# A change to a kernel

A Trainium2 kernel in raw Bass. Each change is traced through the code before it is run; then its result is given, and at the end why.

## The inputs

From the reference program:

~~~python
D_MODEL = 2048
BATCH = 1
SEQ = 256
DEPTH = 1
DEC_BATCH = 8
DEC_SEQ = 8
PAST_LEN = 2048
PAGE_SIZE = 128
HEAD_DIM = 128
CONV_WIDTH = (D_MODEL * 3) // 8
POOL_WIDTH = D_MODEL // 4
CHUNK_WIDTH = D_MODEL - CONV_WIDTH - POOL_WIDTH
CONV_K = 3
CHUNK = 128
N_CHUNK_HEADS = CHUNK_WIDTH // HEAD_DIM
POOL_WINDOWS = (2, 4, 8, 16)
N_POOL_GROUPS = len(POOL_WINDOWS)
POOL_GROUP_DIM = POOL_WIDTH // N_POOL_GROUPS
POOL_BUF = max(POOL_WINDOWS) - 1
IN_WIDTH = 3 * CONV_WIDTH + 2 * CHUNK_WIDTH + POOL_WIDTH
N_EXPERT_GROUPS = 4
EXPERTS_PER_GROUP = 4
N_EXPERTS = N_EXPERT_GROUPS * EXPERTS_PER_GROUP
TOP_K_EXPERT = 2
D_EXPERT = D_MODEL // 4
ALPHA = (2 * DEPTH) ** 0.25
BETA = (8 * DEPTH) ** -0.25
LN_EPS = 1e-5
kernel_name = "hybrid_conv_chunkmlp_pool_hmoe_step"
_drawn_inputs = setup_inputs
def setup_inputs(seed: int = 0) -> dict:
    key = jax.random.key(seed)
    ks = jax.random.split(key, 26)
    f = jnp.float32
    nrm = lambda k, s: jax.random.normal(k, s, f)
    return {
        "x_prompt": nrm(ks[0], (BATCH, SEQ, D_MODEL)),
        "x_sample": nrm(ks[1], (DEC_BATCH, DEC_SEQ, D_MODEL)),
        "state_conv": nrm(ks[2], (DEPTH, DEC_BATCH, CONV_K - 1, CONV_WIDTH)),
        "state_pool": nrm(ks[3], (DEPTH, DEC_BATCH, POOL_BUF, POOL_WIDTH)),
        "w_in": nrm(ks[4], (DEPTH, D_MODEL, IN_WIDTH)) * D_MODEL ** -0.5,
        "conv_w": nrm(ks[5], (DEPTH, CONV_K, CONV_WIDTH)) * CONV_K ** -0.5,
        "sgu_ln_g": 1.0 + 0.1 * nrm(ks[6], (DEPTH, CHUNK_WIDTH)),
        "sgu_ln_b": 0.01 * nrm(ks[7], (DEPTH, CHUNK_WIDTH)),
        "sgu_w": nrm(ks[8], (DEPTH, N_CHUNK_HEADS, CHUNK, CHUNK)) * CHUNK ** -0.5,
        "sgu_b": 1.0 + 0.1 * nrm(ks[9], (DEPTH, N_CHUNK_HEADS, CHUNK)),
        "pool_w": nrm(ks[10], (DEPTH, N_POOL_GROUPS, POOL_GROUP_DIM, POOL_GROUP_DIM)) * POOL_GROUP_DIM ** -0.5,
        "pool_scale": 1.0 + 0.1 * nrm(ks[11], (DEPTH, POOL_WIDTH)),
        "w_out": nrm(ks[12], (DEPTH, D_MODEL, D_MODEL)) * (D_MODEL ** -0.5 * BETA),
        "ln1_g": 1.0 + 0.1 * nrm(ks[13], (DEPTH, D_MODEL)),
        "ln1_b": 0.01 * nrm(ks[14], (DEPTH, D_MODEL)),
        "router_group_w": nrm(ks[15], (DEPTH, D_MODEL, N_EXPERT_GROUPS)) * D_MODEL ** -0.5,
        "router_group_b": 0.01 * nrm(ks[16], (DEPTH, N_EXPERT_GROUPS)),
        "router_expert_w": nrm(ks[17], (DEPTH, D_MODEL, N_EXPERTS)) * D_MODEL ** -0.5,
        "router_expert_b": 0.01 * nrm(ks[18], (DEPTH, N_EXPERTS)),
        "expert_w_gate": nrm(ks[19], (DEPTH, N_EXPERTS, D_MODEL, D_EXPERT)) * D_MODEL ** -0.5,
        "expert_w_up": nrm(ks[20], (DEPTH, N_EXPERTS, D_MODEL, D_EXPERT)) * D_MODEL ** -0.5,
        "expert_w_down": nrm(ks[21], (DEPTH, N_EXPERTS, D_EXPERT, D_MODEL)) * (D_EXPERT ** -0.5 * BETA),
        "ln2_g": 1.0 + 0.1 * nrm(ks[22], (DEPTH, D_MODEL)),
        "ln2_b": 0.01 * nrm(ks[23], (DEPTH, D_MODEL)),
    }
def setup_inputs(seed=0):
    import zlib
    import numpy as np
    out = dict(_drawn_inputs(seed))
    spreads = {}
    factors = {'sgu_ln_b': 5.804,
     'ln1_b': 3.563,
     'router_group_b': 8.0,
     'router_expert_b': 14.886,
     'ln2_b': 5.779}
    for name, (base, spread) in spreads.items():
        noise = np.random.default_rng([zlib.crc32(name.encode()), seed]).standard_normal(out[name].shape)
        drawn = base * np.exp(spread * noise) if base else spread * noise
        out[name] = __import__('jax').numpy.asarray(drawn.astype(out[name].dtype))
    for name, factor in factors.items():
        out[name] = (out[name] * factor).astype(out[name].dtype)
    return out
~~~

## The kernel

This version passes the check below. Parts that the changes do not touch are left out, as marked.

~~~python
import concourse.bass as bass
from concourse import mybir
FP32 = mybir.dt.float32
F32R = mybir.dt.float32r
INT32 = mybir.dt.int32
ALU = mybir.AluOpType
ACT = mybir.ActivationFunctionType
AXX = mybir.AxisListType.X
P = 128
ALPHA = 2 ** 0.25
EPS = 1e-5
class Tally:
    def __init__(self, sem):
        self.sem, self.value, self.base, self.per = sem, 0, 0, None
    def inc(self, instruction):
        instruction.then_inc(self.sem, 1)
        self.value = self.value + 1
        self.base += 1
        return self.value
    def enter(self, turn, per):
        self.start, self.per = self.base, per
        self.value = self.base + turn * per
    def leave(self, turns):
        assert self.base - self.start == self.per, (self.base - self.start, self.per)
        self.base = self.value = self.start + self.per * turns
def hybrid_trunk_kernel(nc, x_prompt, x_sample, state_conv, state_pool, w_in, conv_w, sgu_ln_g,
# ... lines 27 to 30 left out
    D = x_prompt.shape[2]
    SEQ = x_prompt.shape[1]
    NB, NT = x_sample.shape[0:2]
    NTOK = SEQ + NB * NT
    TILES = [(0, P), (P, P), (SEQ, NTOK - SEQ)]
    KT = D // P
    CONV = state_conv.shape[3]
    POOL = state_pool.shape[3]
    CHW = D - CONV - POOL
    CT, HT, PT = CONV // P, CHW // P, POOL // P
    PBUF = state_pool.shape[2]
    NG, NE = rg_w.shape[2], re_w.shape[2]
    EG = NE // NG
    F = w_gate.shape[3]
    FT = F // P
    GW = 2 * P
    CK = 8
    CH = CK * GW
    RING = 3
    G_P, G_V, G_U, G_H, G_C, G_B, G_O = 0, 2, 5, 8, 11, 14, 17
    G_END = G_O + D // GW
# ... lines 52 to 58 left out
    USE = {name: n for n, name in enumerate(uses)}
    USE_O = len(uses)
    USE_R = USE_O + 2 * (G_END - G_O)
    uses = ["bias"] + [f"r{i}{q}" for i in range(3) for q in range(4)] + ["lgT", "lg", "pos"]
    USE.update({name: USE_R + n for n, name in enumerate(uses)})
    C = 64
    ROUNDS = -(-NTOK // C)
    STEPS = ROUNDS * NE
    HD = D // 2
    HK = KT // 2
    FH = F // 2
    PAIRS = 4
    USES = PAIRS + FT
    BIG = 4096.0
    KB = 1024
    base = (nc.sbuf_base + 63) // 64 * 64
    def at(name, offset, shape, dt=FP32):
        return nc.alloc_sbuf_tensor_at(name, shape, dt, offset=base + offset, align_bytes=4)
    RAW0 = 0
    RING_HI = RAW0 + 6 * 8 * KB
    RING_LO = RING_HI + 24 * KB
    TOK0 = RING_LO + 24 * KB
    XA = TOK0 + 24 * KB
    XT_B = KT * NTOK * 4
    YT_HI0, YT_LO0 = XA + 2 * XT_B, XA + 3 * XT_B
    MISC = XA + 4 * XT_B
# ... lines 85 to 89 left out
    w_lo = [at(f"w_lo{s}", RING_LO + s * 8 * KB, [P, CH], F32R) for s in range(RING)]
    tok = at("tok", TOK0, [P, 3, D])
    brow = at("brow", TOK0, [P, 3, D])[64:65, 2, 0:HT * P].rearrange("p (h c) -> p h c", h=HT)
    xT_hi = at("xT_hi", XA, [P, KT, NTOK], F32R)
# ... lines 94 to 96 left out
    ROW = NTOK * 4
    T0 = RAW0 + 24 * KB
    ZW = 2 + SEQ + NB * (2 + NT)
    PW = PBUF + SEQ + NB * (PBUF + NT)
# ... lines 101 to 131 left out
    CO = MISC + PT * ROW
    ident = at("ident", CO, [P, P])
    before = at("before", CO + 512, [P, P])
# ... lines 135 to 150 left out
    rbias_all = at("rbias_all", XA + 48384, [1, NG + NE])
    yout = at("yout", XA + 16 * KB, [P, HD])
    onehot = at("onehot", XA + 54 * KB, [P, 3, 2, C])
    xg = at("xg", XA + 56 * KB, [P, HD])
    xgT = at("xgT", XA + 60 * KB, [P, HK, 2, C])
    aT = at("aT", XA + 64 * KB, [P, FT // 2, 2, C])
    silu = at("silu", XA + 65 * KB, [P, FH])
# ... lines 158 to 160 left out
    def little(name, shape, dt=FP32):
        n = 4
        for d in shape[1:]:
            n *= d
        t = at(name, small[0], shape, dt)
        small[0] += n
        assert small[0] <= CO
        return t
# ... lines 169 to 177 left out
    LG = NG + 1
# ... lines 179 to 195 left out
    ps = nc.alloc_psum_tensor("ps", [P, 8, 512], FP32)
    S = nc.alloc_semaphore
# ... lines 198 to 227 left out
    xg_ready = [S(f"xg_ready{i}") for i in range(3)]
    x1_ready = [S(f"x1_ready{i}") for i in range(3)]
    x1_stored = S("x1_stored")
    lgT_pad, lgT_ready, logits_ready = S("lgT_pad"), S("lgT_ready"), S("logits_ready")
# ... lines 232 to 236 left out
    xg_zero = S("xg_zero")
    gathered, scattered = S("gathered"), S("scattered")
    silu_ready, a_ready = S("silu_ready"), S("a_ready")
    aT_full, aT_ready = S("aT_full"), S("aT_ready")
    xgT_full, xgT_ready = S("xgT_full"), S("xgT_ready")
    lane_ready = S("lane_ready")
    y_read, yout_free = S("y_read"), S("yout_free")
# ... lines 244 to 253 left out
    x1_dram = nc.dram_tensor("x1_rows", (NTOK, D), FP32).ap()
    sum_dram = nc.dram_tensor("sum_rows", (NTOK, D), FP32).ap()
    x1_halves = x1_dram.rearrange("n (h d) -> (n h) d", h=2)
    sum_halves = sum_dram.rearrange("n (h d) -> (n h) d", h=2)
    def tb(n):
        return n % 2, n // 2 + 1
    def wait_read(eng, *names):
        for name in names:
            b, full = tb(USE[name])
            eng.wait_ge(tb_free[b], full)
    def wait_group_read(eng, g):
        eng.wait_ge(pair_free[g % 3], g // 3 + 1)
    win_v = w_in[0].rearrange("(p t) n -> p t n", t=KT)
    wout_v = w_out[0].rearrange("(j p) n -> p j n", p=P)
    COL_P, COL_V = 3 * CONV + 2 * CHW, 3 * CONV + CHW
    x_tiles = [x_prompt[0, 0:P, :], x_prompt[0, P:SEQ, :], x_sample.rearrange("b t d -> (b t) d")]
    HALF_O = (1, 0)
    def wait_alone(eng, sem, value, turns):
        eng.wait_ge(sem, value)
        eng.sem_inc(turns, 1)
# ... lines 274 to 291 left out
    def sp_program(sp):
        def load_x(i):
            m = TILES[i][1]
            sp.dma_start(tok[0:m, i, :], x_tiles[i]).then_inc(x_in[i], 16)
        load_x(0)
        load_x(1)
# ... lines 298 to 317 left out
        def out_chunk(c, k, h, col):
            wait_alone(sp, lo_ready, c - RING + 1, sp_turns)
            sp.dma_start(raw[k][:, :].rearrange("p (t n) -> p t n", t=CK),
                         wout_v[:, CK * h:CK * h + CK, col]).then_inc(raw_full[k], 16)
# ... lines 322 to 370 left out
    def pe_mixer(pe):
        def bank_of(n, add=0):
            b, full = tb(n)
            if n >= 2:
                pe.wait_ge(tb_free[b], full - 1 + add)
            return b, ps[:, TB0 + b, :]
        pe.wait_ge(pool_const, 6)
        for i, (t0, m) in enumerate(TILES):
            pe.wait_ge(x_in[i], 16)
            for q in range(4):
                b, bank = bank_of(USE[f"x{i}{q}"])
                for t in range(4):
                    last = pe.transpose(bank[:, P * t:P * t + m], tok[0:m, i, 4 * q + t::KT],
                                        ident[0:m, 0:m])
                last.then_inc(tb_full[b], 1)
        X, Y = (xT_hi, xT_lo), (yT_hi, yT_lo)
# ... lines 387 to 432 left out
        wait_group_read(pe, G_V + 2)
        for i, (t0, m) in enumerate(TILES):
            for q, heads in enumerate((range(0, 4), range(4, HT))):
                b, bank = bank_of(USE[f"v{i}{q}"])
                for h in heads:
                    last = pe.transpose(bank[0:m, P * (h % 4):P * (h % 4) + P], vT[:, h, t0:t0 + m],
                                        ident[:, :])
                last.then_inc(tb_full[b], 1)
# ... lines 441 to 491 left out
    def split_hi(act, c, turn=0, per=0):
        k = c % 3
        act.wait_ge(raw_full[k], 16 * (c // 3 + 1) + turn * (16 * per // 3))
        if c >= RING:
            act.wait_ge(w_used, c - RING + 1 + turn * per)
        act.activation(w_hi[k][:, :], raw[k][:, :], ACT.Copy).then_inc(hi_ready, 1)
    def split_lo(dve, c, turn=0, per=0):
        k = c % 3
        dve.wait_ge(hi_ready, c + 1 + turn * per)
        dve.tensor_tensor(w_lo[k][:, :], raw[k][:, :], w_hi[k][:, :].bitcast(FP32), ALU.subtract)\
           .then_inc(lo_ready, 1)
    def act_mixer(act):
        def copy_use(name, out, in_of):
            b, full = tb(USE[name])
            act.wait_ge(tb_full[b], full)
            act.activation(out, in_of(ps[:, TB0 + b, :]), ACT.Copy).then_inc(tb_free[b], 1)
        def copy_group(g, out):
            pair = g % 3
            act.wait_ge(w_used, 2 * g + 2)
            act.activation(out, ps[:, 2 * pair:2 * pair + 2, 0:NTOK], ACT.Copy)\
               .then_inc(pair_free[pair], 1)
        def y_hi(first, n):
            act.activation(yT_hi[:, first:first + n, :], tmp[:, 0:n, :], ACT.Copy).then_inc(yhi_ready, 1)
        for i, (t0, m) in enumerate(TILES):
            for q in range(4):
                if (i, q) == (1, 2):
                    split_hi(act, 0)
                b, full = tb(USE[f"x{i}{q}"])
                act.wait_ge(tb_full[b], full)
                act.activation(xT_hi[:, 4 * q:4 * q + 4, t0:t0 + m],
                               ps[:, TB0 + b, :].rearrange("p (t c) -> p t c", t=4)[:, :, 0:m],
                               ACT.Copy).then_inc(xhi_ready, 1)
        def sample_new(g2, width, hist):
            return g2.rearrange("p j (b t) -> p j b t", b=NB)[:, :, :, hist:hist + NT]
        for g in range(G_O + 1):
# ... lines 527 to 529 left out
            if g in (1, 2):
# ... lines 531 to 539 left out
                for f in range(2):
                    out = pext[:, 2 * k + f, PBUF + SEQ:PW].rearrange("p (b t) -> p b t", b=NB)
                    last = act.activation(out[:, :, PBUF:PBUF + NT],
                                          ps[:, 2 * k + f, SEQ:NTOK].rearrange("p (b t) -> p b t", b=NB),
                                          ACT.Copy)
                    last.then_inc(pair_free[k] if f else act_step, 1)
            if g == 2:
                copy_use("par", parT[:, :], lambda bank: bank[:, 0:3 * CT + PT])
                for j in range(PT):
# ... lines 549 to 551 left out
                    act.activation(out[:, :, 0:PBUF],
                                   ps[:, TB0 + b, P * j:P * j + NB * PBUF].rearrange("p (b t) -> p b t", b=NB),
                                   ACT.Copy).then_inc(tb_free[b] if j == PT - 1 else act_step, 1)
                copy_use("sconv", zstate[:, :, :],
                         lambda bank: bank[:, 0:CT * 2 * NB].rearrange("p (j c) -> p j c", j=CT))
# ... lines 557 to 576 left out
            if g == 6:
                for i, (t0, m) in enumerate(TILES):
                    copy_use(f"v{i}0", vtok[0:m, i, 0:4 * P], lambda bank: bank[0:m, :])
                    copy_use(f"v{i}1", vtok[0:m, i, 4 * P:CHW], lambda bank: bank[0:m, 0:CHW - 4 * P])
# ... lines 581 to 613 left out
        def copy_out_group(k, turn=0):
            g = G_O + k
            pair = g % 3
            act.wait_ge(w_used, 2 * g + 2 + 6 * turn)
            if k >= 3 or not isinstance(turn, int):
                b, full = tb(USE_O + 2 * k + 1)
                act.wait_ge(tb_full[b], full - 3 + 3 * turn)
            act.activation(mixT[k % 3][:, :, :], ps[:, 2 * pair:2 * pair + 2, 0:NTOK], ACT.Copy)\
               .then_inc(pair_free[pair], 1)
# ... lines 623 to 633 left out
    def dve_mixer(dve):
        steps = Tally(dve_step)
        def link(instruction):
            dve.wait_ge(dve_step, steps.inc(instruction))
        def y_lo(first, n, count):
            dve.wait_ge(yhi_ready, count)
            dve.tensor_tensor(yT_lo[:, first:first + n, :], tmp[:, 0:n, :],
                              yT_hi[:, first:first + n, :].bitcast(FP32), ALU.subtract)\
               .then_inc(ylo_ready, 1)
            dve.wait_ge(ylo_ready, count)
        def norm_scale():
            dve.tensor_scalar(vstd[:, :], vmv[:, :, 1], EPS, None, ALU.add).then_inc(var_ready, 1)
# ... lines 646 to 648 left out
        link(dve.reciprocal(rcount[:, :], rcount[:, :]))
        for i, (t0, m) in enumerate(TILES):
            for q in range(4):
                if (i, q) == (1, 2):
                    split_lo(dve, 0)
                b, full = tb(USE[f"x{i}{q}"])
                dve.wait_ge(xhi_ready, 4 * i + q + 1)
                dve.tensor_tensor(xT_lo[:, 4 * q:4 * q + 4, t0:t0 + m],
                                  ps[:, TB0 + b, :].rearrange("p (t c) -> p t c", t=4)[:, :, 0:m],
                                  xT_hi[:, 4 * q:4 * q + 4, t0:t0 + m].bitcast(FP32), ALU.subtract)\
                   .then_inc(tb_free[b], 1)
        def samples(t, j, hist):
            return t[:, j, hist + SEQ:].rearrange("p (b t) -> p b t", b=NB)
        def new(t):
            return t[:, SEQ:NTOK].rearrange("p (b t) -> p b t", b=NB)
        for g in range(G_O + 2):
# ... lines 665 to 667 left out
            if g == 2:
# ... lines 669 to 672 left out
                for n, dst in enumerate((sum_a, sum_b, sum_a, sum_b)):
# ... lines 674 to 690 left out
                    if n < PT - 1:
                        link(last)
                    else:
                        last.then_inc(diff_ready, 1)
                    src = dst
# ... lines 696 to 704 left out
            if g == 6:
                dve.wait_ge(gb_in, 32)
                for i, (t0, m) in enumerate(TILES):
                    wait_read(dve, f"v{i}0", f"v{i}1")
                    for q in range(2):
# ... lines 710 to 713 left out
                link(dve.reciprocal(vrstd[:, :], vrstd[:, :]))
                for i, (t0, m) in enumerate(TILES):
                    link(dve.scalar_tensor_tensor(out=vtok[0:m, i, :], in0=vtok[0:m, i, :],
                                                  scalar=vmv[0:m, i, 0:1], in1=sg_g[0:m, :],
# ... lines 718 to 775 left out
        def residual(k, turn=0):
            n = USE_O + 2 * k
            col = slice(GW * k, GW * (k + 1)) if isinstance(turn, int) else \
                bass.ds(turn * (3 * GW) + GW * k, GW)
            b, full = tb(n)
            dve.wait_ge(tb_full[b], full + 3 * turn)
            dve.scalar_tensor_tensor(out=tok[:, 0:2, col], in0=tok[:, 0:2, col], scalar=ALPHA,
                                     in1=ps[:, TB0 + b, :].rearrange("p (i c) -> p i c", i=2),
                                     op0=ALU.mult, op1=ALU.add).then_inc(tb_free[b], 1)
            b2, full2 = tb(n + 1)
            dve.wait_ge(tb_full[b2], full2 + 3 * turn)
            dve.scalar_tensor_tensor(out=tok[0:64, 2, col], in0=tok[0:64, 2, col], scalar=ALPHA,
                                     in1=ps[0:64, TB0 + b2, 0:GW], op0=ALU.mult, op1=ALU.add)\
               .then_inc(tb_free[b2], 1)
            dve.wait_ge(tb_free[b], full + 3 * turn)
            dve.wait_ge(tb_free[b2], full2 + 3 * turn)
            kk = k if isinstance(turn, int) else 3 * turn + k
            for i, (t0, m) in enumerate(TILES):
                out = xstats[0:m, i, bass.ds(kk, 1), :].rearrange("p a b -> p (a b)") \
                    if not isinstance(turn, int) else xstats[0:m, i, kk, :]
                steps.inc(dve.bn_stats(out, tok[0:m, i, col]))
        with dve.Fori(0, 2) as s:
            steps.enter(s, 9)
# ... lines 799 to 815 left out
        dve.wait_ge(dve_step, steps.value)
        for i, (t0, m) in enumerate(TILES):
            link(dve.bn_aggr(vmv[0:m, i, :], xstats[0:m, i, :, :].rearrange("p a b -> p (a b)")))
        norm_scale()
# ... lines 820 to 824 left out
    def each_expert(eng, r, step):
        with eng.Fori(0, NE - 1) as e:
            step(r * NE + e, e, False)
        step(r * NE + NE - 1, NE - 1, True)
    def each_round(eng, one_round):
        one_round(0)
        eng.wait_ge(facts_ready, 1)
        most = eng.value_load(fullest[0:1, 0:1], min_val=0, max_val=NTOK)
        with eng.If(most > C):
            with eng.Fori(1, ROUNDS) as r:
                with eng.If(most > r * C):
                    one_round(r)
    gate_v = w_gate[0].rearrange("e (h p c) f -> p e h c f", h=2, c=HK)
    up_v = w_up[0].rearrange("e (h p c) f -> p e h c f", h=2, c=HK)
    down_v = w_down[0].rearrange("e (j p) d -> p e j d", p=P)
    def sp_expert(sp, n, e, first):
        one = bass.ds(e, 1)
        for j in range(PAIRS):
            if not first:
                wait_alone(sp, ring_used, j + 1 - USES + n * USES, sp_turns)
            elif j == 1:
# ... lines 846 to 850 left out
                  .then_inc(gu_full[j], 16)
        for f in range(FT):
            if not first:
                wait_alone(sp, ring_used, PAIRS + f + 1 - USES + n * USES, sp_turns)
            sp.dma_start(down_w[f][:, :].rearrange("p (j d) -> p j d", j=1),
                         down_v[:, one, f, :].rearrange("p e d -> p e d")).then_inc(down_full[f], 16)
    def sp_experts(sp):
        sp.wait_ge(ylo_ready, 7)
        sp.wait_ge(small_out, 16 * (4 + NB))
        sp_expert(sp, 0, 0, True)
        with sp.Fori(1, NE) as e:
            sp_expert(sp, e, e, False)
        sp.wait_ge(facts_ready, 1)
        most = sp.value_load(fullest[0:1, 0:1], min_val=0, max_val=NTOK)
        with sp.If(most > C):
            with sp.Fori(1, ROUNDS) as r:
                with sp.If(most > r * C):
                    with sp.Fori(0, NE) as e:
                        sp_expert(sp, r * NE + e, e, False)
    def sp_finish(sp):
        sp.dma_start(lng[:, :], ln2_g[0:1, :].to_broadcast([P, D])).then_inc(ln2_in, 16)
        sp.dma_start(lnb[:, :], ln2_b[0:1, :].to_broadcast([P, D])).then_inc(ln2_in, 16)
        sp.wait_ge(experts_done, 1)
        for i, (t0, m) in enumerate(TILES):
            for h in range(2):
                col = slice(D // 2 * h, D // 2 * (h + 1))
                sp.dma_start(tok[0:m, i, col], sum_dram[t0:t0 + m, col]).then_inc(fin_in[i][h], 16)
        y_tiles = [y_prompt[0, 0:P, :], y_prompt[0, P:SEQ, :], y_sample.rearrange("b t d -> (b t) d")]
        for i, (t0, m) in enumerate(TILES):
            sp.wait_ge(fin_ready[i], 1)
            sp.dma_start(y_tiles[i], tok[0:m, i, :]).then_inc(y_out, 16)
        sp.wait_ge(y_out, 16 * 3)
        sp.wait_ge(copy_out, 16)
        sp.wait_ge(small_out, 16 * (4 + NB))
    def pool_experts(pool):
        pool.wait_ge(ylo_ready, 7)
        for k, src in enumerate((ln1_g, ln1_b)):
            pool.dma_start(gb_nat[:, k, :], src[0].rearrange("(p t) -> p t", t=KT)).then_inc(gb_nat_in, 16)
        pool.iota(token_i[:, :], [[P, 3]], base=-int(BIG), channel_multiplier=1).then_inc(pool_const, 1)
        pool.affine_select(out=earlier[:, :, :], in_=ones[:, 0:16].rearrange("p (j i) -> p j i", j=4),
                           compare_op=ALU.is_gt, fill=0.0, base=0, pattern=[[1, 4], [-1, 4]],
                           channel_multiplier=0).then_inc(pool_const, 1)
        pool.wait_ge(pool_const, 13)
        pool.tensor_copy(token[:, :], token_i[:, :]).then_inc(pool_const, 1)
        pool.iota(lane_i[:, :], [[0, 1]], base=0, channel_multiplier=1).then_inc(lane_ready, 1)
        pool.wait_ge(lane_ready, 1)
        pool.tensor_copy(lane[:, :], lane_i[:, :]).then_inc(lane_ready, 1)
        pool.wait_ge(lane_ready, 2)
        pool.tensor_scalar(row_base[:, :], lane[:, :], float(C), 2.0 * BIG, ALU.is_ge, ALU.add)\
            .then_inc(lane_ready, 1)
        pool.wait_ge(w_used, CHUNKS1)
        pool.memset(xg[:, :], 0.0).then_inc(xg_zero, 1)
        pool.wait_ge(xg_zero, 1)
        pool.sem_inc(yout_free, 1)
        pool.memset(lgT[:, NTOK:3 * P], 0.0).then_inc(lgT_pad, 1)
        pool.wait_ge(gb_in, 64)
        for i in (0, 2):
            m = TILES[i][1]
            pool.wait_ge(xg_ready[i], 1)
            pool.tensor_tensor(tok[0:m, i, :], tok[0:m, i, :], lnb[0:m, :], ALU.add).then_inc(x1_ready[i], 1)
        pool.wait_ge(x1_stored, 16 * 3)
        def gather(n):
            wait_alone(pool, rows_ready, n + 1, pool_turns)
            pool.indirect_dma_start(
                out=xg[:, :], out_offset=None, in_=x1_halves,
                in_offset=bass.IndirectOffsetOnAxis(ap=gather_row[:, 0:1], axis=0),
                bounds_check=2 * NTOK - 1, oob_is_err=False).then_inc(gathered, 16)
        def step(n, e, last):
            if not last:
                gather(n + 1)
            if not (isinstance(n, int) and n == 0):
                wait_alone(pool, scattered, 16 * n, pool_turns)
                pool.sem_inc(yout_free, 1)
            pool.tensor_copy(result_row[:, :], result_rows[:, bass.ds(n, 1)])\
                .then_inc(result_row_ready, 1)
            wait_alone(pool, result_row_ready, n + 1, pool_turns)
            wait_alone(pool, y_read, n + 2, pool_turns)
            if isinstance(n, int) and n == 0:
                pool.wait_ge(base_stored, 16 * 3)
            pool.indirect_dma_start(
                out=sum_halves, out_offset=bass.IndirectOffsetOnAxis(ap=result_row[:, 0:1], axis=0),
                in_=yout[:, :], in_offset=None,
                bounds_check=2 * NTOK - 1, oob_is_err=False, compute_op=ALU.add).then_inc(scattered, 16)
            if last:
                wait_alone(pool, scattered, 16 * n + 16, pool_turns)
        def one_round(r):
            gather(r * NE)
            step(r * NE, 0, False)
            with pool.Fori(1, NE - 1) as e:
                step(r * NE + e, e, False)
            step(r * NE + NE - 1, NE - 1, True)
        each_round(pool, one_round)
        pool.sem_inc(experts_done, 1)
    def pool_finish(pool):
        pool.wait_ge(ln2_in, 32)
        for i in range(2):
            pool.wait_ge(fin_gain, i + 1)
            pool.tensor_tensor(tok[:, i, :], tok[:, i, :], lnb[:, :], ALU.add).then_inc(fin_ready[i], 1)
    GU, AT, Y, SLOT, COUNTS, XT = 0, 1, 2, 4, 5, 6
    def pe_router(pe):
        pe.wait_ge(rw_in, 16 * 4)
        pe.wait_ge(gb_nat_in, 16 * 2)
        b, full = tb(USE["bias"])
        pe.wait_ge(tb_free[b], full - 1)
        for w, col, n in ((rg_nat, 0, NG), (re_nat, NG, NE)):
            out = ps[0:1, TB0 + b, col:col + n]
            for kt in range(KT):
                pe.matmul(out, gb_nat[:, 1, kt:kt + 1], w[:, kt, :], start=(kt == 0), stop=False)
            last = pe.matmul(out, ones[0:1, 0:1], rbias[:, col:col + n], start=False, stop=True)
        last.then_inc(tb_full[b], 1)
        for i, (t0, m) in enumerate(TILES):
            pe.wait_ge(t_ready[i], 1)
            for q in range(4):
                b, full = tb(USE[f"r{i}{q}"])
                pe.wait_ge(tb_free[b], full - 1)
                for t in range(4):
                    last = pe.transpose(ps[:, TB0 + b, P * t:P * t + m], tok[0:m, i, 4 * q + t::KT],
                                        ident[0:m, 0:m])
                last.then_inc(tb_full[b], 1)
        pe.wait_ge(rw_ready, 2)
        pe.wait_ge(bias_ready, 1)
        wait_read(pe, "r22", "r23")
        b, full = tb(USE["lgT"])
        out = ps[0:NG + NE, TB0 + b, 0:NTOK]
        for kt in range(KT):
            pe.matmul(out, rw[:, kt, :], x1T[:, kt, :], start=(kt == 0), stop=False)
        for i, (t0, m) in enumerate(TILES):
            last = pe.matmul(out[:, t0:t0 + m], rbias_all[:, :], ones[0:1, 0:m], start=False, stop=(i == 2))
        last.then_inc(tb_full[b], 1)
        b, full = tb(USE["lg"])
        pe.wait_ge(lgT_ready, 1)
        pe.wait_ge(lgT_pad, 1)
        for i in range(3):
            last = pe.transpose(ps[:, TB0 + b, (NG + NE) * i:(NG + NE) * (i + 1)], lgT[:, P * i:P * (i + 1)],
                                ident[0:NG + NE, 0:NG + NE])
        last.then_inc(tb_full[b], 1)
        pe.wait_ge(mask_ready, 1)
        b, full = tb(USE["pos"])
        pe.wait_ge(tb_free[b], full - 1)
        for i, (t0, m) in enumerate(TILES):
            out = ps[:, TB0 + b, NE * i:NE * (i + 1)]
            for i2 in range(i):
                pe.matmul(out, ones[:, :], mask[:, i2, :], start=(i2 == 0), stop=False)
            last = pe.matmul(out, before[0:m, :], mask[0:m, i, :], start=(i == 0), stop=True)
        last.then_inc(tb_full[b], 1)
    def pe_experts(pe):
        def slots(n, e):
            pe.wait_ge(onehot_ready, n + 1)
            for i, (t0, m) in enumerate(TILES):
                fact = facts[0:m, i, e, :] if isinstance(e, int) else \
                    facts[0:m, i, bass.ds(e, 1), :].rearrange("p a b -> p (a b)")
                last = pe.matmul(ps[:, SLOT, 0:2], onehot[0:m, i, :, :].rearrange("p h c -> p (h c)"), fact,
                                 start=(i == 0), stop=(i == 2))
            last.then_inc(slots_made, 1)
        def tokens(n):
            pe.wait_ge(gathered, 16 * n + 16)
            for q in range(2):
                for t in range(4):
                    c = 4 * q + t
                    last = pe.transpose(ps[:, XT + q, P * t:P * (t + 1)], xg[:, c::HK], ident[:, :])
                last.then_inc(xgT_full, 1)
        def step(n, e, last_step):
            pe.wait_ge(xgT_ready, 2 * n + 2)
            for j in range(PAIRS):
                pe.wait_ge(gu_full[j], 32 * n + 32)
                h, w = j // 2, gu_w[j][:, :, :].rearrange("p g (c f) -> p g c f", c=4)
                for c in range(4):
                    x = xgT[:, 4 * (j % 2) + c, h, :]
                    for side in range(2):
                        last = pe.matmul(ps[C * side:C * (side + 1), GU, :], x,
                                         w[:, :, c, FH * side:FH * (side + 1)],
                                         start=(j == 0 and c == 0), stop=(j == PAIRS - 1 and c == 3))
                last.then_inc(ring_used, 1)
                if j == 0 and not last_step:
                    pe.wait_ge(rows_ready, n + 1)
                    slots(n + 1, e + 1)
            pe.wait_ge(a_ready, n + 1)
            for c in range(FT // 2):
                last = pe.transpose(ps[:, AT, P * c:P * (c + 1)], a_sb[:, P * c:P * (c + 1)], ident[:, :])
            last.then_inc(aT_full, 1)
            pe.wait_ge(facts_ready, 1)
            pe.wait_ge(y_read, n + 1)
            pe.wait_ge(aT_ready, n + 1)
            for f in range(FT):
                pe.wait_ge(down_full[f], 16 * n + 16)
                a = aT[:, f % 2, f // 2, :]
                for q in range(2):
                    for side in range(2):
                        col = HD * side + 512 * q
                        last = pe.matmul(ps[C * side:C * (side + 1), Y + q, :], a,
                                         down_w[f][:, col:col + 512], start=(f == 0), stop=(f == FT - 1))
                last.then_inc(ring_used, 1)
                if f == 1 and not last_step:
                    tokens(n + 1)
        def one_round(r):
            n = r * NE
            if not isinstance(r, int):
                pe.wait_ge(rows_ready, n)
            slots(n, 0)
            if isinstance(r, int):
                for i, (t0, m) in enumerate(TILES):
                    last = pe.matmul(ps[:, COUNTS, 0:NE], ones[0:m, :], mask[0:m, i, :],
                                     start=(i == 0), stop=(i == 2))
                last.then_inc(counted, 1)
            tokens(n)
            each_expert(pe, r, step)
        wait_read(pe, "lg", "pos")
        each_round(pe, one_round)
    def act_router(act):
        act.wait_ge(norm_ready, 1)
        act.activation(tok[:, 1, :], tok[:, 1, :], ACT.Identity, bias=norm_bias[:, 1:2],
                       scale=vrstd[:, 1:2]).then_inc(t_ready[1], 1)
        b, full = tb(USE["bias"])
        act.wait_ge(tb_full[b], full)
        act.copy(rbias_all[:, :], ps[0:1, TB0 + b, 0:NG + NE]).then_inc(tb_free[b], 1)
        act.wait_ge(tb_free[b], full)
        act.sem_inc(bias_ready, 1)
        for i, (t0, m) in enumerate(TILES):
            for q in range(4):
                b, full = tb(USE[f"r{i}{q}"])
                act.wait_ge(tb_full[b], full)
                act.copy(x1T[:, 4 * q:4 * q + 4, t0:t0 + m],
                         ps[:, TB0 + b, :].rearrange("p (t c) -> p t c", t=4)[:, :, 0:m])\
                   .then_inc(tb_free[b], 1)
        b, full = tb(USE["lgT"])
        act.wait_ge(tb_full[b], full)
        act.copy(lgT[:, 0:NTOK], ps[0:NG + NE, TB0 + b, 0:NTOK]).then_inc(tb_free[b], 1)
        act.wait_ge(tb_free[b], full)
        act.sem_inc(lgT_ready, 1)
        b, full = tb(USE["lg"])
        act.wait_ge(tb_full[b], full)
        act.copy(logits[:, :, :].rearrange("p i n -> p (i n)"), ps[:, TB0 + b, 0:3 * (NG + NE)])\
           .then_inc(tb_free[b], 1)
        act.wait_ge(tb_free[b], full)
        act.sem_inc(logits_ready, 1)
        act.wait_ge(gexp_in, 1)
        act.activation(expd[:, :, :], expd[:, :, :], ACT.Exp).then_inc(gexp_out, 1)
        for i, (t0, m) in enumerate(TILES):
            act.wait_ge(x1_ready[i], 1)
            act.dma_start(x1_dram[t0:t0 + m, :], tok[0:m, i, :]).then_inc(x1_stored, 16)
    def act_experts(act):
        act.sem_inc(y_read, 1)
        def tokens(n):
            for q in range(2):
                act.wait_ge(xgT_full, 2 * n + q + 1)
                act.copy(xgT[:, 4 * q:4 * q + 4, :, :].rearrange("p c h s -> p (c h s)"), ps[:, XT + q, :])\
                   .then_inc(xgT_ready, 1)
        def base():
            act.wait_ge(x1_stored, 16 * 3)
            for i, (t0, m) in enumerate(TILES):
                act.mul(tok[0:m, i, :], tok[0:m, i, :], ALPHA).then_inc(alpha_ready, 1)
            for i, (t0, m) in enumerate(TILES):
                act.wait_ge(alpha_ready, i + 1)
                act.dma_start(sum_dram[t0:t0 + m, :], tok[0:m, i, :]).then_inc(base_stored, 16)
        def step(n, e, last_step):
            act.wait_ge(ring_used, USES * n + PAIRS)
            act.activation(silu[:, :], ps[:, GU, 0:FH], ACT.Silu).then_inc(silu_ready, 1)
            act.wait_ge(aT_full, n + 1)
            act.copy(aT[:, :, :, :].rearrange("p c h s -> p (c h s)"), ps[:, AT, 0:FH]).then_inc(aT_ready, 1)
            if not last_step:
                tokens(n + 1)
            act.wait_ge(ring_used, USES * n + USES)
            act.wait_ge(yout_free, n + 1)
            act.copy(yout[:, :].rearrange("p (b c) -> p b c", b=2), ps[:, Y:Y + 2, :]).then_inc(y_read, 1)
        def one_round(r):
            tokens(r * NE)
            if isinstance(r, int):
                base()
            each_expert(act, r, step)
        each_round(act, one_round)
    def act_finish(act):
        for i in range(3):
            act.wait_ge(fin_var, i + 1)
            act.activation(vrstd[:, i:i + 1], vstd[:, i:i + 1], ACT.Sqrt).then_inc(fin_std, 1)
            if i < 2:
                act.wait_ge(fin_scale, i + 1)
                act.activation(tok[:, i, :], tok[:, i, :], ACT.Identity, bias=norm_bias[:, i:i + 1],
                               scale=vrstd[:, i:i + 1]).then_inc(fin_norm, 1)
    def dve_router(dve, steps, link):
        for i in (0, 2):
            m = TILES[i][1]
            dve.tensor_scalar(tok[0:m, i, :], tok[0:m, i, :], vmv[0:m, i, 0:1], vrstd[0:m, i:i + 1],
                              ALU.subtract, ALU.mult).then_inc(t_ready[i], 1)
        dve.wait_ge(gb_in, 64)
        for i, (t0, m) in enumerate(TILES):
            dve.wait_ge(t_ready[i], 1)
            b, full = tb(USE[f"r{i}3"])
            dve.wait_ge(tb_full[b], full)
            dve.tensor_tensor(tok[0:m, i, :], tok[0:m, i, :], lng[0:m, :], ALU.mult)\
               .then_inc(xg_ready[i], 1)
        dve.wait_ge(xg_ready[1], 1)
        dve.tensor_tensor(tok[:, 1, :], tok[:, 1, :], lnb[:, :], ALU.add).then_inc(x1_ready[1], 1)
        def tt(out, a, b, op):
            link(dve.tensor_tensor(out, a, b, op))
        dve.wait_ge(logits_ready, 1)
        rows4 = logits[:, :, :].rearrange("p i (g j) -> p (i g) j", j=4)
        expd4 = expd[:, :, :].rearrange("p i (g j) -> p (i g) j", j=4)
        link(dve.tensor_reduce(most_of[:, :], rows4, AXX, ALU.max))
        dve.tensor_tensor(expd4, rows4, most_of[:, :].unsqueeze(2).to_broadcast([P, 3 * LG, 4]),
                          ALU.subtract).then_inc(gexp_in, 1)
        dve.wait_ge(pool_const, 14)
        SH = [P, 3 * LG, 4, 4]
        others, own = rows4.unsqueeze(2).to_broadcast(SH), rows4.unsqueeze(3).to_broadcast(SH)
        steps.inc(dve.tensor_tensor(beaten[:, :, :, 0:4], others, own, ALU.is_gt))
        tt(beaten[:, :, :, 4:8], others, own, ALU.is_equal)
        tt(beaten[:, :, :, 4:8], beaten[:, :, :, 4:8],
           earlier[:, :, :].unsqueeze(1).to_broadcast(SH), ALU.mult)
        link(dve.tensor_reduce(place_in[:, :, :].rearrange("p i (g j) -> p (i g) j", j=4),
                               beaten[:, :, :, :], AXX, ALU.add))
        link(dve.tensor_scalar(group_of[:, :, :], place_in[:, :, 0:NG], 0.0, None, ALU.is_equal))
        def by(t):
            return t.rearrange("p i (g j) -> p i g j", g=NG)
        in_group = group_of[:, :, :].unsqueeze(3).to_broadcast([P, 3, NG, EG])
        places = place_in[:, :, NG:NG + NE]
        dve.tensor_scalar(chosen[:, :, :], places, 2.0, None, ALU.is_lt).then_inc(chosen_ready, 1)
        dve.wait_ge(chosen_ready, 1)
        dve.tensor_tensor(by(mask[:, :, :]), by(chosen[:, :, :]), in_group, ALU.mult)\
           .then_inc(mask_ready, 1)
        dve.wait_ge(mask_ready, 1)
        dve.wait_ge(gexp_out, 1)
        steps.inc(dve.tensor_reduce(gsum[:, :], expd[:, :, 0:NG], AXX, ALU.add))
        tt(expd[:, :, NG:NG + NE], expd[:, :, NG:NG + NE], mask[:, :, :], ALU.mult)
        link(dve.tensor_reduce(esum[:, :], expd[:, :, NG:NG + NE], AXX, ALU.add))
        tt(esum[:, :], esum[:, :], gsum[:, :], ALU.mult)
        link(dve.reciprocal(esum[:, :], esum[:, :]))
        tt(facts[:, :, :, 1], expd[:, :, NG:NG + NE],
           esum[:, :].unsqueeze(2).to_broadcast([P, 3, NE]), ALU.mult)
        b, full = tb(USE["pos"])
        dve.wait_ge(tb_full[b], full)
        dve.scalar_tensor_tensor(
            out=rank[:, :, 0:NE], in0=ps[:, TB0 + b, 0:3 * NE].rearrange("p (i e) -> p i e", i=3),
            scalar=1.0, in1=mask[:, :, :], op0=ALU.add, op1=ALU.mult).then_inc(tb_free[b], 1)
        dve.wait_ge(tb_free[b], full)
    def dve_more_rounds(dve, steps, link):
        for r in range(1, ROUNDS):
            link(dve.tensor_scalar(rank[:, :, NE * r:NE * (r + 1)], rank[:, :, 0:NE],
                                   -float(C * r), None, ALU.add))
        dve.wait_ge(counted, 1)
        link(dve.tensor_reduce(count_max[:, :], ps[:, COUNTS, 0:NE], AXX, ALU.max))
        link(dve.tensor_copy(fullest[:, 0:1], count_max[:, :]))
        dve.sem_inc(facts_ready, 1)
    def dve_experts(dve, steps, link):
        def place(n):
            for h in range(2):
                last = dve.tensor_tensor(onehot[:, :, h, :], slots[:, 0:C].unsqueeze(1).to_broadcast([P, 3, C]),
                                         rank[:, :, bass.ds(n, 1)].to_broadcast([P, 3, C]), ALU.is_equal)
            last.then_inc(onehot_ready, 1)
        def rows(n):
            dve.wait_ge(slots_made, n + 1)
            dve.tensor_scalar(gather_row[:, :], ps[:, SLOT, 0:1], row_base[:, 0:1], None, ALU.add)
            dve.tensor_scalar(result_rows[:, bass.ds(n, 1)], ps[:, SLOT, 0:1], row_base[:, 0:1], None, ALU.add)
            dve.tensor_copy(gates[:, bass.ds(n, 1)], ps[:, SLOT, 1:2]).then_inc(rows_ready, 1)
        def step(n, e, last_step):
            if not last_step:
                place(n + 1)
                rows(n + 1)
            dve.wait_ge(silu_ready, n + 1)
            dve.wait_ge(rows_ready, n + 1)
            dve.scalar_tensor_tensor(out=a_sb[:, :], in0=ps[:, GU, FH:F], scalar=gates[:, bass.ds(n, 1)],
                                     in1=silu[:, :], op0=ALU.mult, op1=ALU.mult).then_inc(a_ready, 1)
        def one_round(r):
            n = r * NE
            place(n)
            rows(n)
            if isinstance(r, int):
                dve_more_rounds(dve, steps, link)
            each_expert(dve, r, step)
        dve.wait_ge(lane_ready, 3)
        each_round(dve, one_round)
    def dve_finish(dve):
        steps = Tally(fin_step)
        def link(instruction):
            dve.wait_ge(fin_step, steps.inc(instruction))
        def statistics(i):
            m = TILES[i][1]
            for q in range(4):
                if q % 2 == 0:
                    dve.wait_ge(fin_in[i][q // 2], 16)
                steps.inc(dve.bn_stats(xstats[0:m, i, q, :], tok[0:m, i, 512 * q:512 * (q + 1)]))
            dve.wait_ge(fin_step, steps.value)
            link(dve.bn_aggr(vmv[0:m, i, :], xstats[0:m, i, 0:4, :].rearrange("p a b -> p (a b)")))
            dve.tensor_scalar(vstd[:, i:i + 1], vmv[:, i, 1:2], EPS, None, ALU.add).then_inc(fin_var, 1)
        def reciprocal(i):
            dve.wait_ge(fin_std, i + 1)
            link(dve.reciprocal(vrstd[:, i:i + 1], vrstd[:, i:i + 1]))
        for i in range(2):
            statistics(i)
            reciprocal(i)
            dve.scalar_tensor_tensor(out=norm_bias[:, i:i + 1], in0=vmv[:, i, 0:1], scalar=-1.0,
                                     in1=vrstd[:, i:i + 1], op0=ALU.mult, op1=ALU.mult)\
               .then_inc(fin_scale, 1)
        dve.wait_ge(ln2_in, 32)
        for i in range(2):
            dve.wait_ge(fin_norm, i + 1)
            dve.tensor_tensor(tok[:, i, :], tok[:, i, :], lng[:, :], ALU.mult).then_inc(fin_gain, 1)
        statistics(2)
        m = TILES[2][1]
        x = tok[0:m, 2, :]
        link(dve.scalar_tensor_tensor(out=x, in0=x, scalar=vmv[0:m, 2, 0:1], in1=lng[0:m, :],
                                      op0=ALU.subtract, op1=ALU.mult))
        reciprocal(2)
        dve.scalar_tensor_tensor(out=x, in0=x, scalar=vrstd[0:m, 2:3], in1=lnb[0:m, :],
                                 op0=ALU.mult, op1=ALU.add).then_inc(fin_ready[2], 1)
    with nc.Block() as block:
        @block.sync
        def _(sp):
            sp_program(sp)
            sp_experts(sp)
            sp_finish(sp)
        @block.gpsimd
        def _(pool):
            pool_program(pool)
            pool_experts(pool)
            pool_finish(pool)
        @block.scalar
        def _(act):
            act_mixer(act)
            act_router(act)
            act_experts(act)
            act_finish(act)
        @block.tensor
        def _(pe):
            pe_mixer(pe)
            pe_router(pe)
            pe_experts(pe)
        @block.vector
        def _(dve):
            steps, link = dve_mixer(dve)
            dve_router(dve, steps, link)
            dve_experts(dve, steps, link)
            dve_finish(dve)
_INS = ["x_prompt", "x_sample", "state_conv", "state_pool", "w_in", "conv_w", "sgu_ln_g", "sgu_ln_b",
        "sgu_w", "sgu_b", "pool_w", "pool_scale", "w_out", "ln1_g", "ln1_b", "router_group_w",
        "router_group_b", "router_expert_w", "router_expert_b", "expert_w_gate", "expert_w_up",
        "expert_w_down", "ln2_g", "ln2_b"]
def kernel(**inputs):
    import numpy as np
    import concourse.bacc as bacc
    from concourse import mybir as mb
    from concourse.bass_utils import run_bass_kernel_spmd
    nc = bacc.Bacc("TRN2", target_bir_lowering=False, num_devices=1)
    arrays, args = {}, []
    for name in _INS:
        a = np.ascontiguousarray(inputs[name])
        arrays[f"in_{name}"] = a
        args.append(nc.dram_tensor(f"in_{name}", a.shape, mb.dt.from_np(a.dtype),
                                   kind="ExternalInput").ap())
    b, s, d = inputs["x_prompt"].shape
    nb, nt = inputs["x_sample"].shape[0:2]
    depth, _, rows, conv = inputs["state_conv"].shape
    prows, pool = inputs["state_pool"].shape[2:4]
    chunk = inputs["sgu_ln_g"].shape[1]
    outs = [(b, s, d), (nb, nt, d), (depth, b, rows, conv), (depth, b, prows, pool),
            (depth, nb, rows, conv), (depth, nb, prows, pool), (depth, nb, nt, chunk)]
    for i, shape in enumerate(outs):
        args.append(nc.dram_tensor(f"out_{i}", shape, mb.dt.float32, kind="ExternalOutput").ap())
# ... lines 1307 to 1310 left out
~~~

## The check

Each version is built for the chip and then run in the instruction-level simulator with its race detector on. The run must end, and the outputs must be finite and agree with the reference within bounds. A version can fail by a data race, a semaphore race, a deadlock, NaN or inf, wrong values, a read of memory that it has not written, or a refusal by the build. The simulator fills memory that was never written with NaN and refuses most reads of bytes that still belong to an earlier tile. The race detector takes semaphore waits and drains, with what follows from them, as order. Queue order serves between TensorE's matmuls and transposes, except in the row-tile case below; on another engine it does not order a compute instruction's write after an earlier compute instruction's read, whatever the distance. It also counts as data races, when nothing orders them, two engines on one PSUM bank and 32-partition quadrant, reads included; two matmuls from different row tiles of one tiling mode into one bank and quadrant; and two Pool instructions in which different Q7 cores both read or both write the same 16 partitions, the cores being counted from each operand's start partition. A wait on an engine's compute instruction covers its earlier compute instructions. Most reads of SBUF or PSUM bytes last written under another tensor's name are refused, padding included.

## Change 1, to the kernel above

~~~diff
--- before.py
+++ after.py
@@ -934,7 +934,8 @@
             if last:
                 wait_alone(pool, scattered, 16 * n + 16, pool_turns)
         def one_round(r):
-            gather(r * NE)
+            if not isinstance(r, int):
+                gather(r * NE)
             step(r * NE, 0, False)
             with pool.Fori(1, NE - 1) as e:
                 step(r * NE + e, e, False)
@@ -1002,8 +1003,19 @@
                 last = pe.matmul(ps[:, SLOT, 0:2], onehot[0:m, i, :, :].rearrange("p h c -> p (h c)"), fact,
                                  start=(i == 0), stop=(i == 2))
             last.then_inc(slots_made, 1)
+        def first_tokens():
+            for i in range(3):
+                pe.wait_ge(x1_ready[i], 1)
+            for q in range(2):
+                for t in range(4):
+                    for h in range(2):
+                        out = ps[:, XT + q, P * t + C * h:P * t + C * (h + 1)]
+                        for i, (t0, m) in enumerate(TILES):
+                            last = pe.matmul(out, tok[0:m, i, HD * h + 4 * q + t:HD * (h + 1):HK],
+                                             onehot[0:m, i, h, :], start=(i == 0), stop=(i == 2))
+                last.then_inc(xgT_full, 1)
         def tokens(n):
-            pe.wait_ge(gathered, 16 * n + 16)
+            pe.wait_ge(gathered, 16 * n)
             for q in range(2):
                 for t in range(4):
                     c = 4 * q + t
@@ -1052,7 +1064,9 @@
                     last = pe.matmul(ps[:, COUNTS, 0:NE], ones[0:m, :], mask[0:m, i, :],
                                      start=(i == 0), stop=(i == 2))
                 last.then_inc(counted, 1)
-            tokens(n)
+                first_tokens()
+            else:
+                tokens(n)
             each_expert(pe, r, step)
         wait_read(pe, "lg", "pos")
         each_round(pe, one_round)
@@ -1097,6 +1111,7 @@
                    .then_inc(xgT_ready, 1)
         def base():
             act.wait_ge(x1_stored, 16 * 3)
+            act.wait_ge(xgT_full, 2)
             for i, (t0, m) in enumerate(TILES):
                 act.mul(tok[0:m, i, :], tok[0:m, i, :], ALPHA).then_inc(alpha_ready, 1)
             for i, (t0, m) in enumerate(TILES):
@@ -1214,6 +1229,7 @@
             rows(n)
             if isinstance(r, int):
                 dve_more_rounds(dve, steps, link)
+                dve.wait_ge(xgT_full, 2)
             each_expert(dve, r, step)
         dve.wait_ge(lane_ready, 3)
         each_round(dve, one_round)
~~~

### Trace

1. Hunks in order.
- Pool `one_round`: `gather(r * NE)` is dropped when `r` is the Python int 0. Touches `xg`, `gather_row`, `gathered`, `pool_turns`.
- PE `first_tokens()`: 48 matmuls from `tok` and `onehot` into banks XT and XT+1 (6, 7). Waits on `x1_ready`, increments `xgT_full`.
- PE `tokens(n)`: the threshold on `gathered` goes from 16n+16 to 16n.
- PE `one_round`: round 0 calls `first_tokens()`, later rounds `tokens(n)`.
- ACT `base`: a new wait for `xgT_full` 2.
- DVE `one_round`: a new wait for `xgT_full` 2 before `each_expert` in round 0.

2. Do the `gathered` counts fit? Round 0 has steps n=0..15, and `if not last: gather(n + 1)` issues gathers 1..15. `tokens(1)` wants 16, met by the first. A middle trip, `tokens(8)`, wants 128, met by the eighth. `tokens(15)` wants 240, met by the fifteenth. Round 1 issues `gather(16)`, making 256, and `tokens(16)` wants 16*16 = 256. Round 1 ends at 240+256 = 496, and `gather(32)` brings 512 = 16*32. Every threshold meets exactly its own gather.

3. Can two gathers share the semaphore in flight? `gather(2)` waits `rows_ready` 3. That needs `slots_made` 3, issued in PE step 1 after `xgT_ready` 4, hence after `tokens(1)` waited for `gathered` 16. The same chain protects `xg` and `gather_row` against the next write. Gather 0 has no reader left to protect, so `rows(1)` may overwrite `gather_row` once `slots_made` 2 is reached.

4. What else did gather 0 supply? Its wait for `rows_ready` 1 stood before `result_row` is copied from `result_rows[:, 0]`. Now `gather(1)` comes first in `step(0, 0, False)` and waits for `rows_ready` 2, which is stronger. The contents of `xg` come from `pool.memset(xg[:, :], 0.0)` followed by `pool.wait_ge(xg_zero, 1)`, so lanes that gather 1 skips out of bounds hold zeros under the right name. `x1_stored` 48 is still awaited before any gather. `wait_alone` adds one fewer to `pool_turns`; no printed line waits on it, and `pool_program` is left out.

5. Shapes and legality of the new matmuls. NTOK = 320 and m = 128, 128, 64. The stationary slice, with HD = 1024, HK = 8 and c = 4q+t, runs from 1024h+c to 1024(h+1) by 8. For c = 7, h = 1 it is 1031..2047, 128 elements; for c = 0 also 128. The moving operand is [m, 64] and the output is [128, 64] at column 128t+64h, the last ending at 512, within one bank. Both operands are FP32 in SBUF starting at partition 0, and the output is FP32 PSUM.

6. Are the values the same layout? The old path transposes `xg[:, c::HK]`, so out[p, lane] = xg[lane, 8p+c]. `row_base` adds 1 for lanes from 64 up, so those lanes hold half 1. Lane 64h+s thus gives x1[token, 1024h+8p+c]. The new output at column 128t+64h+s sums `tok[token, 1024h+8p+c]` times `onehot[token, h, s]`, the same element. `place(0)` writes both h slices alike from `slots[:, 0:C]` against `rank`, the same selector from which the gather row numbers are formed. An empty slot yields a sum of zeros, as a zeroed `xg` lane did.

7. Accumulation bits. Each of the eight column ranges in a bank is one group, i = 0,1,2, with `start=(i == 0)`. The Trainium skill's PSUM page says that such a start clears the written bits of the whole bank but not its data. The groups do not interleave: (t=0,h=0) finishes its three matmuls before (t=0,h=1) starts. A cleared bit on a finished range changes nothing. Is the K=64 matmul of tile 2 another row tile? It starts at partition 0, as the K=128 ones do, so no two row tiles of one mode meet in the bank.

8. Is `tok` complete when PE reads it? `x1_ready[0]` and `[2]` are on Pool's lnb addition, `x1_ready[1]` on DVE's. PE waits for all three. Tile 2 is read only in rows 0:64, while `brow` lives on partition 64, so no bytes of another name are touched. The store to `x1_dram` is another reader and does no harm.

9. Who overwrites `tok` next? ACT's `act.mul(tok...)` in `base`, after `xgT_full` 2. That increment is on the last matmul of q=1 and so covers q=0. ACT's `tokens(0)` has already waited for the same value. The later loads in `sp_finish` follow `experts_done`.

10. Who overwrites `onehot` next? `place(1)` in DVE step 0. `slots_made` 1 alone would leave the 48 new readers unordered. The added `dve.wait_ge(xgT_full, 2)` stands before `each_expert`, which contains `place(1)`. Later rounds use `tokens`, with no `onehot` readers beyond `slots`.

11. PSUM banks 6 and 7. `TB0` is defined in a left-out line; `wait_read(pe, "lg", "pos")` covers both transpose buffers in any case, as the two uses have neighbouring numbers. ACT copies bank 6 after `xgT_full` 1 while PE fills bank 7: different banks. `tokens(1)` rewrites them after `aT_ready` 1, which ACT issues after both of its copies.

12. Does the earlier write of `xgT` (XA+60 KiB, 4096 bytes, over the start of yT_lo) meet an old reader? It follows `xgT_full` 1, behind PE's whole earlier program, behind DVE through `onehot_ready` 1 and behind Pool's work through `x1_ready`. The ordering that went away concerned the gather and the x1 stores, which read `tok` and DRAM rather than the XA area. Some buffer offsets in that area are left out.

13. Is there a cycle? PE: `slots(0)` needs `onehot_ready` 1, then `counted`, then `first_tokens` needs `x1_ready`. Those come from DVE's router and from Pool, both ahead of their expert parts and free of any need for `xgT_full`. DVE: `place(0)`, `rows(0)`, `counted`, then `xgT_full` 2, all of which PE reaches without DVE's next step. ACT has no earlier need. No cycle forms.

14. Semaphore order. Could the increment to 3 on `xgT_full` pass DVE's wait for 2? It comes in `tokens(1)`, after PE `slots(1)`, which needs `onehot_ready` 2 from behind that wait. For ACT, `aT_ready` 1 stands between. `x1_ready` gets one increment each.

15. Forecast: no fault was found. The riskiest new access is PE's read of `onehot` against `place(1)`, closed by `dve.wait_ge(xgT_full, 2)`; next is `tok` against ACT's scaling, closed by the wait in `base`. What remains is the unseen layout and `pool_turns`. The version should pass.

Verdict before the run: it passes the check (chance of passing: 90 in 100).

### Result

The version passed the check. It also gave the right result on a Trainium2 chip.

## Why change 1 passed

A near version failed with a data race:

~~~text
RaceCondition: Single-core race (core 0)
WRITE(onehot_123) without proper synchronization with prior op READ(onehot_123) which is PE instruction #2714, but this WRITE is only synchronized with PE instructions through #2707.
Prior Instruction I-3330 :  PE Matmult out=[dt.float32@ps_set+3200:[[4096, 128], [1, 64]]] in=[dt.float32@onehot_123_set:[[384, 128], [1, 64]], dt.float32@tok_66_set+1:[[6144, 128], [8, 128]]] start_tensor_calc=True stop_tensor_calc=False tile_size=(128, 128) tile_position=(0, 0) 
[cut]
~~~

From that version to this one:

~~~diff
--- before.py
+++ after.py
@@ -1230,4 +1230,5 @@
             if isinstance(r, int):
                 dve_more_rounds(dve, steps, link)
+                dve.wait_ge(xgT_full, 2)
             each_expert(dve, r, step)
         dve.wait_ge(lane_ready, 3)
~~~

The easiest place to break was `onehot`. The old `tokens(0)` read `xg`. The new `first_tokens()` instead reads `onehot[0:m, i, h, :]` in 48 PE matmuls that come after `slots(0)` and `counted`. DVE's next writer of that buffer is `place(1)`, in its first step. Without a further wait, DVE knows only `slots_made` 1 and `counted` 1, both raised before these matmuls. `dve.wait_ge(xgT_full, 2)`, placed before `each_expert`, covers all of them, because value 2 comes from the last matmul of q=1.

The near version lacks only that line. Its message names a write of `onehot` against PE #2714, with PE known only through #2707. The output `ps_set+3200` is bank 6, column 128, and `tok_66_set+1` is t=1, h=0, i=0: the seventh new matmul. That puts #2707 at the last `counted` matmul. The message cuts off the writer; it is likely `place(1)`.

The rule comes from the message and the check: a write needs a wait that covers the earlier reads on the other engine. In the kernel before the change, the last readers were the `slots` matmuls, covered by `slots_made`. ACT's scaling of `tok` is likewise behind `xgT_full` 2, already through ACT's `tokens(0)`.

The trace in hindsight. The forecast was right. Step 10 decided it: it saw that `slots_made` 1 leaves the new readers unordered and named the wait that the near version lacks. The recount agrees: 48 matmuls, `gathered` at 16n for `tokens(n)`, 496 at the end of round 1, and stationary columns 1031 to 2047.

Steps 4, 11 and 12 leaned in part on left-out lines: the use of `pool_turns`, the value of `TB0`, and some offsets in the XA area. The pass leaves no fault there that the check can see, and the chip run gave the right result.

To carry over. When a change gives a shared buffer a new reader on another engine, find the next writer and check that its waits reach the last new read, since waits that covered the old readers may have been raised before it.
